# Rot90 kernel: sharing of the first loads between two DMA queues, and division of the PE-turned outputs into PSUM parts

A Trainium2 kernel in Tile, reviewed for correctness before it was run.

## The reference

~~~python
import numpy as np
def setup_inputs():
    return {
        "x": np.random.randn(8192, 8192).astype(np.float32),
        "k": 1,
    }
def reference(x: np.ndarray, k: int) -> np.ndarray:
    return np.rot90(x, k)
import numpy as _np_drawn
_drawn = setup_inputs
def setup_inputs():
    _np_drawn.random.seed(146725708)
    return _drawn()
~~~

## The kernel before

This version passed the check below.

~~~python
import copy
import concourse.bass as bass
import concourse.tile as tile
from concourse import mybir
P = 128
R = 1024
T = R // P
W = 4096
G = 4
J = W // (G * P)
CH = G * P
F = G * R
SLOTS = T * J - 1
Q = 32
BY_DVE = 1
BY_POOL = 9
BY_PE = [0, 4]
BOTH = T + 2
END = T // 2
H = 2
LAND = 2
OUTS = 3
LINE = 1024
HEAD = 224
def whole_reads(nc):
    for fn in nc.m.functions:
        for block in fn.blocks:
            for n, ins in enumerate(block.instructions):
                if not isinstance(ins, mybir.InstDMACopy):
                    continue
                src = ins.ins[0]
                ap = [list(d) for d in src.ap]
                if len(ap) == 3 and ap[2][0] == 1 and ap[1][0] == ap[2][1]:
                    ap = [ap[0], [1, 1], [1, ap[1][1] * ap[2][1]]]
                    block.instructions[n] = copy.replace(
                        ins,
                        ins=[copy.replace(src, ap=ap)],
                        ant_dge_precooked=False,
                    )
def slot(kk, t, j):
    return t * J + j if kk % 2 == 0 else j * J + t
def kernel_body(tc: tile.TileContext, x: bass.AP, k: bass.AP, out: bass.AP):
    nc = tc.nc
    assert k == 1, f"only k=1 supported, got {k}"
    nc.at_finalize(whole_reads)
    N, M = x.shape
    dt = x.dtype
    macros = [(r0, c0) for r0 in range(0, N, R) for c0 in range(0, M, W)]
    KK = len(macros)
    n_out = KK * J
    n_load = KK * T
    assert T == J
    outs = [(kk, range(T), [j]) for kk in range(KK - 1) for j in range(J)]
    wide = T // END
    for t in range(0, T, END):
        outs.append((KK - 1, range(t, t + END), range(wide)))
    outs += [(KK - 1, range(T), [j]) for j in range(wide, J)]
    assert len(outs) == n_out
    outs = [(*o, [(j, g * P) for j in reversed(o[2]) for g in range(G)]) for o in outs]
    def by_pe(kk):
        if kk in (0, KK - 1):
            return list(range(J))
        return BY_PE if kk < KK - 2 else [*range(0, J, 2), J - 1]
    def in_quadrants(kk, j):
        return j not in by_pe(kk)
    moved = [in_quadrants(kk, js[0]) for kk, _, js, _ in outs]
    parts, seen = {}, 0
    for n, (kk, ts, js, blocks) in enumerate(outs):
        if moved[n]:
            continue
        rows = len(ts) * P
        end = len(blocks) * rows
        ends = [F // H, F - CH, F] if kk < KK - 1 else [F // H, end]
        if kk < KK - 1 and js[0] == J - 1:
            ends = [F // H, F // H + rows, F]
        parts[n] = []
        for i, (lo, hi) in enumerate(zip([0, *ends], ends)):
            cols = [
                f
                for f in range(lo, hi, P)
                if kk == KK - 1 or js[0] < J - 1 or ts[f % rows // P] < T - 1
            ]
            parts[n].append((seen, (i + (kk == KK - 1)) % H, tuple(cols)))
            seen += 1
    def moved_until(n):
        return sum(moved[: n + 1])
    def turned_until(n):
        return sum(len(parts[i]) for i in range(n + 1) if i in parts)
    with tc.tile_critical():
        head = nc.alloc_sbuf_tensor("head", [P, HEAD], dt)
        ident, scratch = head[:, :P], head[:, P : P + 1]
        bufs = [nc.alloc_sbuf_tensor(f"buf{i}", [P, F], dt) for i in range(LAND + OUTS)]
        ring = nc.alloc_sbuf_tensor("ring", [P, SLOTS * CH], dt)
        for b in bufs:
            assert nc.lookup_mloc(b).addr % LINE == 0
        ps = [
            nc.alloc_psum_tensor(f"ps{h}", [P, F // H], mybir.dt.float32)
            for h in range(H)
        ]
        corner = ps[1][:, F // H - CH :]
        s_id = nc.alloc_semaphore("s_id")
        s_land = [nc.alloc_semaphore(f"s_land{i}") for i in range(LAND + OUTS)]
        s_store = [nc.alloc_semaphore(f"s_store{i}") for i in range(LAND + OUTS)]
        s_rev = nc.alloc_semaphore("s_rev")
        s_half = nc.alloc_semaphore("s_half")
        s_ev = nc.alloc_semaphore("s_ev")
        s_corner = nc.alloc_semaphore("s_corner")
        s_freed = nc.alloc_semaphore("s_freed")
        s_dve = nc.alloc_semaphore("s_dve")
        s_act = nc.alloc_semaphore("s_act")
        s_pool = nc.alloc_semaphore("s_pool")
        def load_buf(m):
            if m < T:
                return m % (LAND + OUTS)
            return LAND + 2 if m == T else (m - T - 1) % LAND
        def out_buf(n):
            e = n - (KK * J - J)
            if e < 0:
                return LAND + (n + 1) % OUTS
            ends = [load_buf(n_load - 2)]
            ends += [LAND + (KK * J - J + i + 1) % OUTS for i in range(OUTS)]
            ends += [load_buf(n_load - 1)]
            return ends[e % len(ends)]
        def once(e):
            seen = {}
            def wait(sem, n):
                if seen.get(sem, 0) < n:
                    seen[sem] = n
                    e.wait_ge(sem, n)
            return wait
        def room_for(wait, n):
            b = out_buf(n)
            stores = [i for i in range(n) if out_buf(i) == b]
            loads = [i for i in range(n_load) if load_buf(i) == b]
            if stores:
                wait(s_store[b], 16 * len(stores))
            elif loads:
                taken(wait, loads[-1])
        def taken(wait, m):
            kk, t = divmod(m, T)
            wait(s_rev, max(rev[m, j] for j in range(J)))
            if t == T - 1 and kk < KK - 1:
                wait(s_corner, kk + 1)
        def strides(js, unit):
            for n in range(len(js), 0, -1):
                if len(js) % n:
                    continue
                step = js[1] - js[0] if n > 1 else 1
                jump = js[n] - js[0] if n < len(js) else 0
                if js == [js[0] + i * jump + k * step for i in range(len(js) // n) for k in range(n)]:
                    return [[jump * unit, len(js) // n]] * (n < len(js)) + [[step * unit, n]]
        def split(js):
            while js:
                n = max(n for n in range(1, len(js) + 1) if strides(js[:n], 1))
                yield js[:n]
                js = js[n:]
        pieces, rev = {}, {}
        done = 0
        for m in range(n_load):
            kk, t = divmod(m, T)
            here = by_pe(kk)
            rest = [j for j in range(J) if j not in here]
            if kk == KK - 1:
                got = [here] if t < T - 1 else [here[:wide], here[wide:-1], here[-1:]]
            elif t < T - 1:
                got = [here, rest]
            else:
                inner = [j for j in here if 0 < j < J - 1]
                got = [here[:1], [J - 1], [j for j in rest if j < J - 1], inner]
            got = [part for js in got for part in split(js)]
            pieces[m] = got
            for js in got:
                done += 1
                for j in js:
                    rev[m, j] = done
        def at(v, first, dims):
            return bass.AP(
                tensor=v.tensor, offset=v[:, first : first + 1].offset, ap=[v.ap[0], *dims]
            )
        def landed(b, js):
            return at(bufs[b][:], (js[0] + 1) * CH - 1, [*strides(js, CH), [-1, CH]])
        def chunk(kk, t, js):
            if (kk, t, js[0]) == (KK - 1, T - 1, J - 1):
                return at(ring[:], 0, [[CH, 1], [1, CH]])
            places = [slot(kk, t, j) for j in js]
            assert max(places) < SLOTS
            return at(ring[:], places[0] * CH, [*strides(places, CH), [1, CH]])
        def moves(n, share):
            kk, ts, (j,), _ = outs[n]
            rows = len(ts) * P
            places = [slot(kk, t, j) for t in ts if (t, j) != (T - 1, J - 1)]
            ((step, tiles),) = strides(places, CH)
            for a, q in share:
                yield (
                    at(
                        bufs[out_buf(n)][q * Q : q * Q + Q, :],
                        a * Q,
                        [[rows, G], [P, tiles], [1, Q]],
                    ),
                    at(
                        ring[a * Q : a * Q + Q, :],
                        places[0] * CH + q * Q,
                        [[P, G], [step, tiles], [1, Q]],
                    ),
                )
        pairs = [(a, q) for a in range(P // Q) for q in range(P // Q)]
        def load(e, m):
            r0, c0 = macros[m // T]
            b = load_buf(m)
            lo, hi = 0, P
            if m < BOTH:
                lo, hi = (0, P // 2) if e is nc.sync else (P // 2, P)
            r = r0 + m % T * P
            e.dma_start(
                out=bufs[b][lo:hi, :], in_=x[r + lo : r + hi, c0 : c0 + W]
            ).then_inc(s_land[b], 16)
        def load_in_turn(e, m):
            last = [i for i in range(m) if load_buf(i) == load_buf(m)]
            taken(e.wait_ge, last[-1])
            load(e, m)
        def landings(m):
            return 16 * sum(1 + (i < BOTH) for i in range(m + 1) if load_buf(i) == load_buf(m))
        def turned_in(n):
            kk, _, (j,), _ = outs[n]
            return rev[kk * T + T - 1 - (j == J - 1), j]
        for m in range(LAND + OUTS):
            load(nc.sync, m)
            load(nc.scalar, m)
        with nc.Block() as block:
            @block.gpsimd
            def _(e):
                e.memset(ident, 0.0).then_inc(s_id, 1)
                e.wait_ge(s_id, 1)
                e.affine_select(
                    out=ident,
                    in_=ident,
                    compare_op=mybir.AluOpType.not_equal,
                    fill=1.0,
                    base=0,
                    pattern=[[-1, P]],
                    channel_multiplier=1,
                ).then_inc(s_id, 1)
                wait = once(e)
                for n, (kk, _, js, _) in enumerate(outs):
                    if moved[n]:
                        room_for(wait, n)
                        wait(s_rev, turned_in(n))
                        others = {BY_POOL - 2: s_act, BY_POOL - 1: s_dve}
                        for c, (to, of) in enumerate(moves(n, pairs[BY_DVE : BY_DVE + BY_POOL])):
                            if c in others:
                                wait(others[c], moved_until(n))
                            i = e.tensor_copy(out=to, in_=of)
                        i.then_inc(s_pool, 1)
            @block.sync
            def _(e):
                for m in range(LAND + OUTS, n_load):
                    load_in_turn(e, m)
                for b in range(LAND + OUTS):
                    n = sum(out_buf(i) == b for i in range(n_out))
                    if n:
                        e.wait_ge(s_store[b], 16 * n)
            @block.vector
            def _(e):
                wait = once(e)
                for m in range(n_load):
                    kk, t = divmod(m, T)
                    b = load_buf(m)
                    n = m - T
                    if n >= 0 and moved[n]:
                        room_for(wait, n)
                        wait(s_rev, turned_in(n))
                        for to, of in moves(n, pairs[:BY_DVE]):
                            i = e.tensor_copy(out=to, in_=of)
                        i.then_inc(s_dve, 1)
                    e.wait_ge(s_land[b], landings(m))
                    if n >= 0:
                        if moved[n]:
                            e.wait_ge(s_pool, moved_until(n))
                        else:
                            e.wait_ge(s_half, turned_until(n))
                    for js in pieces[m]:
                        if (m, js[0]) == (n_load - 1, J - 1):
                            e.wait_ge(s_half, turned_until(KK * J - J))
                        if kk < KK - 1 and (t, js[0]) == (T - 1, J - 1):
                            wait(s_rev, rev[m, 0])
                            e.tensor_copy(
                                out=at(bufs[b][:], 0, [[CH, 1], [1, CH]]), in_=landed(b, js)
                            ).then_inc(s_rev, 1)
                            continue
                        turn = e.transpose if in_quadrants(kk, js[0]) else e.tensor_copy
                        turn(out=chunk(kk, t, js), in_=landed(b, js)).then_inc(s_rev, 1)
            @block.tensor
            def _(e):
                wait = once(e)
                e.wait_ge(s_id, 2)
                used = {}
                for n, (kk, ts, js, blocks) in enumerate(outs):
                    if moved[n]:
                        continue
                    rows = len(ts) * P
                    order = [(part, f) for part in parts[n] for f in part[2]]
                    if js[0] == 0 and kk < KK - 1:
                        late = parts[n][-1]
                        order.sort(key=lambda o: (o[0] == late, o[1] % rows, o[1]))
                    last = dict(order)
                    for part, f in order:
                        _, h, cols = part
                        j, off = blocks[f // rows]
                        t = ts[f % rows // P]
                        if kk < KK - 1 and js[0] == 0 and f == parts[n][-1][2][0]:
                            m = kk * T + T - 1
                            wait(s_rev, rev[m, J - 1])
                            wait(s_freed, kk)
                            for g in range(G):
                                i = e.transpose(
                                    corner[:, g * P : g * P + P],
                                    bufs[load_buf(m)][:, g * P : g * P + P],
                                    ident,
                                )
                            i.then_inc(s_corner, 1)
                        if n == KK * J - J and h:
                            wait(s_freed, KK - 1)
                        if used.get(h, part) != part:
                            wait(s_ev, used[h][0] + 1)
                        wait(s_rev, rev[kk * T + t, j])
                        if part == parts[n][0] and f == last[part]:
                            room_for(wait, n)
                        to = cols.index(f) * P
                        i = e.transpose(
                            ps[h][:, to : to + P],
                            chunk(kk, t, [j])[:, 0, off : off + P],
                            ident,
                        )
                        if f == last[part]:
                            i.then_inc(s_half, 1)
                            used[h] = part
            @block.scalar
            def _(e):
                wait = once(e)
                e.wait_ge(s_id, 2)
                e.copy(scratch, ident[:, :1])
                for m in range(LAND + OUTS, BOTH):
                    load_in_turn(e, m)
                for n, (kk, ts, js, blocks) in enumerate(outs):
                    r0, c0 = macros[kk]
                    rows = len(ts) * P
                    b = out_buf(n)
                    if moved[n] or (kk < KK - 1 and js[0] == J - 1):
                        room_for(wait, n)
                    if kk < KK - 1 and js[0] == J - 1:
                        e.wait_ge(s_corner, kk + 1)
                        e.copy(
                            at(bufs[b][:], rows - P, [[rows, G], [1, P]]),
                            at(corner, 0, [[P, G], [1, P]]),
                        ).then_inc(s_freed, 1)
                    if moved[n]:
                        wait(s_rev, turned_in(n))
                        for to, of in moves(n, pairs[BY_DVE + BY_POOL :]):
                            i = e.copy(to, of)
                        i.then_inc(s_act, 1)
                        e.wait_ge(s_pool, moved_until(n))
                    else:
                        for k, h, cols in parts[n]:
                            e.wait_ge(s_half, k + 1)
                            run, deep = len(cols) * P, 1
                            if cols[-1] - cols[0] >= run:
                                run = P * sum(f // rows == cols[0] // rows for f in cols)
                                deep = len(cols) * P // run
                            e.copy(
                                at(bufs[b][:], cols[0], [[rows, deep], [1, run]]),
                                at(ps[h][:], 0, [[run, deep], [1, run]]),
                            ).then_inc(s_ev, 1)
                        e.wait_ge(s_ev, turned_until(n))
                    if kk < KK - 1 and js[0] == J - 1:
                        e.wait_ge(s_freed, kk + 1)
                    groups = len(blocks)
                    top = M - c0 - js[0] * CH - groups * P
                    left = r0 + ts[0] * P
                    e.dma_start(
                        out=out[top : top + groups * P, left : left + rows].rearrange(
                            "(g m) f -> m g f", m=P
                        ),
                        in_=bufs[b][:, : groups * rows].rearrange("m (g f) -> m g f", f=rows),
                    ).then_inc(s_store[b], 16)
_INS = ['x', 'k']
_OUTS = [((8192, 8192), 'float32')]
_NUMBERS = {'k': 1}
def kernel(**inputs):
    import numpy as _np
    import concourse.bacc as _bacc
    import concourse.tile as _tile
    from concourse import mybir as _mybir
    from concourse.bass_utils import run_bass_kernel_spmd as _run
    nc = _bacc.Bacc("TRN2", target_bir_lowering=False, num_devices=1)
    arrays, args = {}, []
    for name in _INS:
        if name in _NUMBERS:
            args.append(_NUMBERS[name])
            continue
        a = _np.ascontiguousarray(inputs[name])
        if a.dtype.kind in "iu":
            a = a.astype(_np.int64)
        arrays[f"in_{name}_dram"] = a
        args.append(nc.dram_tensor(f"in_{name}_dram", a.shape, _mybir.dt.from_np(a.dtype), kind="ExternalInput").ap())
    for i, (shape, dtype) in enumerate(_OUTS):
        dt = _mybir.dt.from_np(_np.dtype(dtype))
        args.append(nc.dram_tensor(f"out_{i}_dram", shape, dt, kind="ExternalOutput").ap())
    with _tile.TileContext(nc) as tc:
        kernel_body(tc, *args)
    r = _run(nc, [arrays], core_ids=[0])
    got = tuple(r.results[0][f"out_{i}_dram"] for i in range(len(_OUTS)))
    return got[0]
~~~

## The change

The first ten loads are shared out anew between the Sync and Scalar queues. Loads 0 to 5 go whole and alternate between the queues, and loads 6 to 9 are split between both by even and odd rows. For the middle macros, the inner outputs that TensorE turns go through PSUM in two halves of 2048 columns instead of three parts. This saves one evacuation copy and one handshake per such output.

~~~diff
--- before.py
+++ after.py
@@ -14,9 +14,10 @@
 Q = 32
 BY_DVE = 1
 BY_POOL = 9
 BY_PE = [0, 4]
-BOTH = T + 2
+EARLY = range(T + 2)
+BOTH = EARLY[-4:]
 END = T // 2
 H = 2
 LAND = 2
 OUTS = 3
@@ -72,8 +73,10 @@
         end = len(blocks) * rows
         ends = [F // H, F - CH, F] if kk < KK - 1 else [F // H, end]
         if kk < KK - 1 and js[0] == J - 1:
             ends = [F // H, F // H + rows, F]
+        if 0 < kk < KK - 1 and 0 < js[0] < J - 1:
+            ends = [F // H, F]
         parts[n] = []
         for i, (lo, hi) in enumerate(zip([0, *ends], ends)):
             cols = [
                 f
@@ -206,27 +209,33 @@
         pairs = [(a, q) for a in range(P // Q) for q in range(P // Q)]
         def load(e, m):
             r0, c0 = macros[m // T]
             b = load_buf(m)
-            lo, hi = 0, P
-            if m < BOTH:
-                lo, hi = (0, P // 2) if e is nc.sync else (P // 2, P)
+            rows = slice(0, P)
+            if m in BOTH:
+                rows = slice(0 if e is nc.sync else 1, P, 2)
             r = r0 + m % T * P
             e.dma_start(
-                out=bufs[b][lo:hi, :], in_=x[r + lo : r + hi, c0 : c0 + W]
+                out=bufs[b][rows, :], in_=x[r : r + P, c0 : c0 + W][rows, :]
             ).then_inc(s_land[b], 16)
+        def queues(m):
+            if m in BOTH:
+                return [nc.sync, nc.scalar]
+            return [nc.scalar if m in EARLY and m % 2 else nc.sync]
         def load_in_turn(e, m):
+            if e not in queues(m):
+                return
             last = [i for i in range(m) if load_buf(i) == load_buf(m)]
             taken(e.wait_ge, last[-1])
             load(e, m)
         def landings(m):
-            return 16 * sum(1 + (i < BOTH) for i in range(m + 1) if load_buf(i) == load_buf(m))
+            return 16 * sum(1 + (i in BOTH) for i in range(m + 1) if load_buf(i) == load_buf(m))
         def turned_in(n):
             kk, _, (j,), _ = outs[n]
             return rev[kk * T + T - 1 - (j == J - 1), j]
         for m in range(LAND + OUTS):
-            load(nc.sync, m)
-            load(nc.scalar, m)
+            for e in queues(m):
+                load(e, m)
         with nc.Block() as block:
             @block.gpsimd
             def _(e):
                 e.memset(ident, 0.0).then_inc(s_id, 1)
@@ -338,9 +347,9 @@
             def _(e):
                 wait = once(e)
                 e.wait_ge(s_id, 2)
                 e.copy(scratch, ident[:, :1])
-                for m in range(LAND + OUTS, BOTH):
+                for m in EARLY[LAND + OUTS :]:
                     load_in_turn(e, m)
                 for n, (kk, ts, js, blocks) in enumerate(outs):
                     r0, c0 = macros[kk]
                     rows = len(ts) * P
~~~

## The check

The check is the build for the chip, then a run in the instruction-level simulator with its race detector on. The run must end, and the outputs must be finite and agree with the reference within bounds. The ways it can end:

A. it passes
B. a data race: two accesses to the same memory (SBUF, PSUM or DRAM) that nothing orders, a PSUM bank conflict among them
C. a semaphore race: a wait that different increments can meet, or an increment or clear that is not ordered with a wait and can change what the wait sees
D. deadlock or hang: instructions wait on each other for ever, whether the build finds the cycle, the simulator stops, or the run times out
E. NaN or inf turns up in an output or on the way
F. wrong values: finite, but they differ from the reference by more than the check allows
G. a read of memory that was never written or still holds another tile's data, or an access out of bounds
H. the build refuses the kernel: no space, an operand or instruction that the hardware rules do not allow, or a check of the builder such as low-precision accumulation
I. the chip stops the program with an error

## The review, before the run

Constants: T = J = 8, CH = 512, F = 4096, KK = 16, 128 loads and 128 outputs. `EARLY` is 0..9 and `BOTH` is 6..9.

**Load queues.** Before the block, loads 0, 2 and 4 go on Sync and 1 and 3 on Scalar. Inside it, Scalar issues 5 and half of 6..9; Sync returns early for 5, issues the other halves, then takes 10..127. Every load is issued once, or once per half. The old code already relied on `e is nc.sync` inside the block, so `e not in queues(m)` should work by identity.

**`s_land` counts.** Buffer 0 takes loads 0, 5, 9, 11 and so on, giving 16, 32, 64, 80. Buffer 1 takes 1, 6, 10, giving 16, 48, 64. Buffer 2 takes 2 and 7 (16, 48), and buffer 4 takes 4 and 8 (16, 48). `landings` uses the same `i in BOTH`, so the numbers agree. A buffer is reloaded only after `taken(e.wait_ge, last[-1])`. That wait follows VectorE's read, which followed the earlier landing, so increments of successive loads cannot mix.

**Early progress.** Scalar's last early wait needs VectorE through load 5. VectorE waits on no output before m = 8, so there is no cycle.

**Interleaved rows.** `slice(0 if e is nc.sync else 1, P, 2)` gives even and odd partitions with the same rows of `x`. The Trainium skill's "SBUF — State Buffer" page demands a step of one row in dim 0 for compute engines. These are DMAs, whose partition also comes from dim 0, so a step of two there is not excluded. The two halves are disjoint byte for byte. A race detector that uses partition bounding boxes would complain, a small risk.

**PSUM parts.** `ps[1]` has 2048 columns, and `corner = ps[1][:, F // H - CH :]` is its columns 1536..2047, one whole bank. The ring has 63 slots, so chunk (t = 7, j = 7) of each macro before the last has no slot. TensorE transposes it into `corner` during output j = 0, at `f == parts[n][-1][2][0]`. ScalarE reads it only at output j = 7, under `js[0] == J - 1`, and then increments `s_freed`. The bank is therefore live across outputs j = 1..6.

The old `ends = [F // H, F - CH, F]` kept out of it. Its part 1 is 1536 columns wide (ps[1] columns 0..1535), and the last 512 went to `ps[0]`. Output j = 7 uses only 896 columns of `ps[1]`.

The new `ends = [F // H, F]` makes part 1 the columns f = 2048..3968, sixteen blocks with h = 1. `to = cols.index(f) * P` runs to 1920, so the blocks f = 3584..3968 land on columns 1536..2047, exactly `corner`. The condition selects j = 4 for kk = 1..13 (`BY_PE = [0, 4]`) and j = 2, 4, 6 for kk = 14. All lie between the corner's write and its read.

Nothing holds TensorE back: `wait(s_ev, used[h][0] + 1)` covers only the previous part in `ps[1]`, and `wait(s_freed, kk)` stands only at the j = 0 corner write and guards the previous macro's corner.

**Race or wrong value?** Corner write and part 1 are both on TensorE, in order. ScalarE waits `s_half` for the overwriting part before it reaches j = 7, so its corner read is ordered after the overwrite. The next macro's corner write waits `s_freed`. Every access is ordered, and the value read is simply the wrong one: for kk = 1..13, tiles t = 4..7 of column group 3 of chunk j = 4. Everything is written and finite.

The damage is one 512 × 128 output block in each of 14 macros, about 917,000 of 67 million elements (1.4 %). On random data these differ at order one, and a pure permutation should match exactly.

**Counts.** `parts`, `turned_until`, `s_half` and `s_ev` all come from the same list, so two parts instead of three stays consistent. The copy with run = 2048 and deep = 1 has the shape part 0 already uses. Macro 0 keeps three parts and macro 15 has no corner.

The least trusted place is `ends = [F // H, F]` against `corner`.

A 4 %, B 6 %, C 1 %, D 2 %, E 1 %, F 80 %, G 1 %, H 4 %, I 1 %

Forecast: F

## The result

The version gave wrong values.

~~~text
output 0 (8192, 8192): relative error 1.653e-01 (under 2e-2 is asked for); farthest at (4130, 1956): 3.3911962509155273 for -3.5926620960235596
~~~

## The repair

A later version passed the same check. Against the failing version:

~~~diff
--- before.py
+++ after.py
@@ -74,8 +74,6 @@
         ends = [F // H, F - CH, F] if kk < KK - 1 else [F // H, end]
         if kk < KK - 1 and js[0] == J - 1:
             ends = [F // H, F // H + rows, F]
-        if 0 < kk < KK - 1 and 0 < js[0] < J - 1:
-            ends = [F // H, F]
         parts[n] = []
         for i, (lo, hi) in enumerate(zip([0, *ends], ends)):
             cols = [
@@ -380,8 +378,6 @@
                                 at(ps[h][:], 0, [[run, deep], [1, run]]),
                             ).then_inc(s_ev, 1)
                         e.wait_ge(s_ev, turned_until(n))
-                    if kk < KK - 1 and js[0] == J - 1:
-                        e.wait_ge(s_freed, kk + 1)
                     groups = len(blocks)
                     top = M - c0 - js[0] * CH - groups * P
                     left = r0 + ts[0] * P
~~~

## Which parts matter

Each of these was run through the same check:

- only the part of the repair at lines 77 to 78 (from `if 0 < kk < KK - 1 and 0 < js[0] < J - 1:`) of the failing version: passed the check
- only the part of the repair at lines 383 to 384 (from `if kk < KK - 1 and js[0] == J - 1:`) of the failing version: gave wrong values, as before

## Why

The fault is the pair of lines `if 0 < kk < KK - 1 and 0 < js[0] < J - 1:` / `ends = [F // H, F]`. They let TensorE write over a PSUM bank that still holds another output's data.

Each of the two PSUM tensors has F // H = 2048 fp32 columns. `corner = ps[1][:, F // H - CH :]` is columns 1536..2047 of `ps[1]`. The ring has `SLOTS = T * J - 1` = 63 slots, so in every macro before the last the 64th chunk (t = 7, j = 7) has no slot. TensorE transposes it into `corner` during output j = 0. ScalarE copies it out only at output j = 7, under `js[0] == J - 1`. In between, the bank has to be left alone.

Under the old split `[F // H, F - CH, F]`, the second part is f = 2048..3583, that is `ps[1]` columns 0..1535. The third part goes back to `ps[0]`, so such an output leaves `corner` alone.

Under the new split, the second part is sixteen blocks with h = 1. `to = cols.index(f) * P` reaches 1920, so the blocks at f = 3584, 3712, 3840 and 3968 land on columns 1536..2047. The outputs affected are j = 4 for kk = 1..13 and j = 2, 4, 6 for kk = 14. Each of them runs after the corner is written and before it is read.

No wait prevents this. `wait(s_ev, used[h][0] + 1)` covers only the previous part in `ps[1]`, which was already evacuated. TensorE's `s_freed` waits stand before a later corner write and, under `n == KK * J - J and h`, before the last macro's first output writes `ps[1]`. Nothing is unordered either. The two writes are in TensorE's program order, and ScalarE waits on `s_half` for the overwriting part before it reaches j = 7. So the race detector had nothing to report.

The tool's message agrees with this.
- In position (4130, 1956), the column gives x row 1956, so r0 = 1024 and t = (1956 − 1024) // 128 = 7.
- The row gives x column 8191 − 4130 = 4061, so c0 = 0 and j = 4061 // 512 = 7. That is the corner of macro kk = 2.
- By the code, the value found there belongs at (6050, 1572) of the output: chunk j = 4, group 3, t = 4. No run shows this.
- The damage is 14 macros × 512 × 128 = 917,504 elements of 67,108,864, or 1.367 %. If wrong and right values are independent with equal variance, and the relative error is a ratio of root sums of squares, it is √(2 × 0.01367) ≈ 0.1653, which is the printed figure.

The repair that counts is the removal of lines 77 to 78. Alone it passed the check. It cures the fault, because the second part of a middle output again ends at column 1535 and the corner survives until j = 7.

The other part removes `e.wait_ge(s_freed, kk + 1)` before the store. Alone it still gave wrong values, and the first part alone passed, so it is not part of the cure. By the code it looks like a redundant wait, provided that ScalarE's copies finish in order. A later ScalarE copy is already waited for, through `s_ev` in the TensorE-turned branch, or through `s_pool`, which GpSimd raises only after waiting on `s_act`. The full repair passed without it.

The new load sharing (`EARLY`, `BOTH`, `queues`, interleaved rows) stays in the repaired version and passes, so it is not at fault.

Keeping the two-part split would need the corner out of that bank while those outputs run, for instance by another home for it or an earlier evacuation. Neither was run.

## On a chip

A chip should give the same wrong values with no error, because the overwrite is ordered and sits in the program itself. This rests on the code and on the Trainium skill's "PSUM — Partial Sum Buffer" page, which says that matmuls complete in program order and their PSUM writes land in issue order; no chip run is shown.

## The review in hindsight

The review named the cause and the right letter. The deciding step was to treat `corner` as live from output j = 0 to output j = 7: "The bank is therefore live across outputs j = 1..6." It then set the new column range against it with `to = cols.index(f) * P`.

It also separated a race from an ordered overwrite by following `s_half` and `s_freed`, which is what put the forecast at F rather than B. Its count of 14 blocks of 512 × 128 fits the printed error.

It stopped at the 1.4 % share of elements and did not turn that into a relative error. The square root of twice that share is about 0.165, well over the bound of 2e-2.

The doubts it closed about the load queues and the interleaved rows were closed rightly, since those lines remain in the version that passed.

## What to carry to other kernels

When a change widens or merges the use of a buffer, list every other alias into that buffer and the span from its write to its read. An odd-looking split, such as three parts where two would fit, may exist to keep clear of such an alias.
A race detector says nothing about an overwrite that is fully ordered; tracing the lifetime or comparing the values can show it.
When a comparison fails, map the printed index back to its tile: here it pointed straight at the one chunk kept in the overwritten bank.
